# A change to a kernel

A Trainium2 kernel in raw Bass. Each change is traced through the code before it is run; then its result is given, and at the end why.

## The inputs

From the reference program:

~~~python
D_MODEL = 1024
BATCH = 1
SEQ = 512
DEPTH = 1
ATTN_HEADS = 8
ATTN_HEAD_DIM = 64
ATTN_WIDTH = ATTN_HEADS * ATTN_HEAD_DIM
HGRN_HEADS = 8
HGRN_HEAD_DIM = 64
HGRN_WIDTH = HGRN_HEADS * HGRN_HEAD_DIM
MIX_WIDTH = ATTN_WIDTH + HGRN_WIDTH
IN_SIZES = (ATTN_WIDTH, ATTN_WIDTH, ATTN_WIDTH, HGRN_WIDTH, HGRN_WIDTH, HGRN_WIDTH, HGRN_WIDTH)
IN_WIDTH = sum(IN_SIZES)
MOBA_BLOCK = 256
MOBA_TOPK = 3
Q_BLOCK = 64
HGRN_CHUNK = 64
N_BUCKETS = 32
MAX_DISTANCE = 128
N_GROUPS = 4
EXPERTS_PER_GROUP = 4
N_EXPERTS = N_GROUPS * EXPERTS_PER_GROUP
EXPERT_TOPK = 2
D_EXPERT = 512
LN_EPS = 1e-5
RMS_EPS = 1e-6
DEEPNORM_ALPHA = (2.0 * DEPTH) ** 0.25
DEEPNORM_BETA = (8.0 * DEPTH) ** -0.25
kernel_name = 'hybrid_moba_hgrn2_hiermoe_deepnorm'
_drawn_inputs = setup_inputs
def setup_inputs(seed: int = 0) -> dict:
    key = jax.random.key(seed)
    ks = jax.random.split(key, 20)
    f32 = jnp.float32
    nrm = lambda k, shape: jax.random.normal(k, shape, f32)
    beta = DEEPNORM_BETA
    col_scale = jnp.concatenate([jnp.full((s,), sc, f32) for s, sc in
                                 zip(IN_SIZES, (1.0, 1.0, beta, 1.0, 1.0, beta, 1.0))])
    return {
        'x': nrm(ks[0], (BATCH, SEQ, D_MODEL)),
        'w_in': nrm(ks[1], (DEPTH, D_MODEL, IN_WIDTH)) * D_MODEL ** -0.5 * col_scale,
        't5_bias': nrm(ks[2], (N_BUCKETS, ATTN_HEADS)) * 0.5,
        'hgrn_lb_logits': nrm(ks[3], (DEPTH + 1, HGRN_WIDTH)) * 0.5,
        'hgrn_norm_w': 1.0 + 0.01 * nrm(ks[4], (DEPTH, HGRN_WIDTH)),
        'w_o': nrm(ks[5], (DEPTH, MIX_WIDTH, D_MODEL)) * MIX_WIDTH ** -0.5 * beta,
        'ln1_g': 1.0 + 0.01 * nrm(ks[6], (DEPTH, D_MODEL)),
        'ln1_b': 0.01 * nrm(ks[7], (DEPTH, D_MODEL)),
        'w_group': nrm(ks[8], (DEPTH, D_MODEL, N_GROUPS)) * D_MODEL ** -0.5,
        'b_group': 0.01 * nrm(ks[9], (DEPTH, N_GROUPS)),
        'w_expert': nrm(ks[10], (DEPTH, N_GROUPS, D_MODEL, EXPERTS_PER_GROUP)) * D_MODEL ** -0.5,
        'b_expert': 0.01 * nrm(ks[11], (DEPTH, N_GROUPS, EXPERTS_PER_GROUP)),
        'w_gate': nrm(ks[12], (DEPTH, N_EXPERTS, D_MODEL, D_EXPERT)) * D_MODEL ** -0.5,
        'w_up': nrm(ks[13], (DEPTH, N_EXPERTS, D_MODEL, D_EXPERT)) * D_MODEL ** -0.5,
        'w_down': nrm(ks[14], (DEPTH, N_EXPERTS, D_EXPERT, D_MODEL)) * D_EXPERT ** -0.5 * beta,
        'ln2_g': 1.0 + 0.01 * nrm(ks[15], (DEPTH, D_MODEL)),
        'ln2_b': 0.01 * nrm(ks[16], (DEPTH, D_MODEL)),
    }
def setup_inputs(seed=0):
    import zlib
    import numpy as np
    out = dict(_drawn_inputs(seed))
    spreads = {}
    factors = {'t5_bias': 3.17,
     'hgrn_lb_logits': 2.69,
     'hgrn_norm_w': 8.0,
     'ln1_g': 4.435,
     'ln1_b': 4.144,
     'b_group': 8.0,
     'b_expert': 8.0,
     'ln2_g': 5.722,
     'ln2_b': 5.715}
    for name, (base, spread) in spreads.items():
        noise = np.random.default_rng([zlib.crc32(name.encode()), seed]).standard_normal(out[name].shape)
        drawn = base * np.exp(spread * noise) if base else spread * noise
        out[name] = jnp.asarray(drawn.astype(out[name].dtype))
    for name, factor in factors.items():
        out[name] = (out[name] * factor).astype(out[name].dtype)
    return out
~~~

## The kernel

This version passes the check below. Parts that the changes do not touch are left out, as marked.

~~~python
import math
from contextlib import ExitStack
import numpy as np
import concourse.bass as bass
from concourse import mybir
F32 = mybir.dt.float32
F32R = mybir.dt.float32r
I32 = mybir.dt.int32
U32 = mybir.dt.uint32
ALU = mybir.AluOpType
ACT = mybir.ActivationFunctionType
AX = mybir.AxisListType
P = 128
SEQ, D, WIDTH, HEADS, DH = 512, 1024, 512, 8, 64
T = SEQ // P
KD = D // P
PAIRS = HEADS // 2
CH = 64
NCH = SEQ // CH
N_BUCKETS, MAX_DISTANCE = 32, 128
NG, EPG, NE, DE = 4, 4, 16, 512
NL = NG + NE
LN_EPS, RMS_EPS = 1e-5, 1e-6
ALPHA = 2.0 ** 0.25
SCALE = DH ** -0.5
BIG = 1.0e30
STRIP = SEQ + P
F_FLOOR = 2.0 ** -63
CAP = 128
ROUNDS = SEQ // CAP - 1
OV_SLOTS = [0, 1, 2, 9, 10, 11]
PAD_PAIR = 4 * SEQ
UNIT = 2048
RING = 12
WBUF = 3
MIX_RING = 3
BLOCKS = [4, 3, 5, 6, 0, 1, 2]
WIN_UNITS = 2 * len(BLOCKS)
WO_UNITS = 4
MIX_UNITS = WIN_UNITS + WO_UNITS
LEVELS = [32, 16, 8, 4, 2, 1]
GROUPS = 4 * (1 + len(LEVELS))
C_ID, C_TRI, C_ONE = 0, P, 2 * P
C_MASK = 3 * P
C_SCAN = C_MASK + 64 * (1 + len(LEVELS))
C_W4 = C_SCAN + SEQ
C_E16 = C_W4 + 4
C_PAIR = C_E16 + NE
C_PAD = C_PAIR + 4 * T
NC = C_PAD + 2 * NE
# ... lines 51 to 77 left out
def build(nc, t, out):
    with ExitStack() as ctx:
        def sb(name, shape, dt=F32):
            return ctx.enter_context(nc.sbuf_tensor(name, shape, dt))
        def sem(name):
            return ctx.enter_context(nc.semaphore(name))
        def sems(name, n):
            return [sem(f"{name}{i}") for i in range(n)]
        x1_dram = nc.dram_tensor("x1_dram", (SEQ, D), F32).ap()
        pair_dram = nc.dram_tensor("pair_dram", (2 * SEQ, D), F32).ap()
        slot_dram = nc.dram_tensor("slot_dram", (SEQ * NE, 2), I32).ap()
        strip_dram = nc.dram_tensor("strip_dram", (HEADS, STRIP), F32).ap()
# ... lines 90 to 92 left out
        act_hi = sb("act_hi", [P, KD, SEQ], F32R)
        act_lo = sb("act_lo", [P, KD, SEQ], F32R)
        misc = sb("misc", [P, 5120])
        cst = sb("cst", [P, NC])
# ... lines 97 to 108 left out
        def flat(slot):
            return ring[:, slot, :]
        x_tok = ring[:, 10:12, :].rearrange("p a (b d) -> p (a b) d", d=D)
        hq = flat(3).rearrange("p (a s) -> p a s", a=PAIRS)
        hk = flat(4).rearrange("p (a s) -> p a s", a=PAIRS)
        hb = flat(5).rearrange("p (a s) -> p a s", a=PAIRS)
        wlev = [flat(7).rearrange("p (a s) -> p a s", a=PAIRS), flat(6).rearrange("p (a s) -> p a s", a=PAIRS)]
        qe = flat(8).rearrange("p (a s) -> p a s", a=PAIRS)
        logf = flat(9).rearrange("p (a s) -> p a s", a=PAIRS)
        ke_tok = flat(9).rearrange("p (i c) -> p i c", i=T)
        amat = flat(10).rearrange("p (g n) -> p g n", g=4)
        hv = flat(11).rearrange("p (i c) -> p i c", i=T)
        mix_r = flat(3).rearrange("p (i c) -> p i c", i=T)
        sq = flat(6)
        state = misc[:, 0:1024].rearrange("p (b a v) -> p b a v", b=2, a=PAIRS)
        gate = misc[:, 1024:3072].rearrange("p (i c) -> p i c", i=T)
        abd = misc[:, 3072:4096].rearrange("p (b i t) -> p b i t", b=2, i=T)
        aq = flat(5).rearrange("p (a s) -> p a s", a=PAIRS)
        ak = flat(6).rearrange("p (a s) -> p a s", a=PAIRS)
        av = flat(7).rearrange("p (i c) -> p i c", i=T)
        strips = ring[:, 8:10, :].rearrange("p a (h n) -> p (a h) n", n=SEQ)
        mix_a = misc[:, 1024:3072].rearrange("p (i c) -> p i c", i=T)
# ... lines 131 to 148 left out
        def o_off(i):
            return P * (i * (i + 1) // 2)
        def p_buf(h, i):
            return flat(10 + h % 2)[:, o_off(i):o_off(i) + P * (i + 1)]
        def pt_buf(h, i):
            if h % 2 == 0:
                return flat(4)[:, o_off(i):o_off(i) + P * (i + 1)]
            if i < 3:
                return flat(10)[:, 1280 + o_off(i):1280 + o_off(i) + P * (i + 1)]
            return flat(4)[:, 1280:1280 + P * (i + 1)]
        def f_pair(i):
            return flat(6 + i)
# ... lines 161 to 181 left out
        def rcol(*shape):
            n = int(np.prod(shape))
            v = rt[:, T * NE + r_at[0]:T * NE + r_at[0] + n]
            r_at[0] += n
            names = "abcd"[:len(shape)]
            return v.rearrange("p (%s) -> p %s" % (" ".join(names), " ".join(names)), **dict(zip(names, shape)))
# ... lines 188 to 192 left out
        psum = ctx.enter_context(nc.psum_tensor("psum", [P, 8, 512], F32))
        s_ident, s_const, s_x, s_lb, s_small = sem("s_ident"), sem("s_const"), sem("s_x"), sem("s_lb"), sem("s_small")
        s_raw = sems("s_raw", RING)
        s_hi, s_lo, s_used = sem("s_hi"), sem("s_lo"), sem("s_used")
        s_xt, s_xthi, s_xtlo = sem("s_xt"), sem("s_xthi"), sem("s_xtlo")
        s_evac = sem("s_evac")
        s_dve, s_act, s_pool = sem("s_dve"), sem("s_act"), sem("s_pool")
        s_lbready, s_lnf, s_kk, s_scan = sem("s_lbready"), sem("s_lnf"), sem("s_kk"), sem("s_scan")
        s_eb, s_d, s_ed, s_qe, s_ke = sem("s_eb"), sem("s_d"), sem("s_ed"), sem("s_qe"), sem("s_ke")
        s_w, s_zero = sem("s_w"), sem("s_zero")
        s_ket, s_ketok, s_kv, s_state = sem("s_ket"), sem("s_ketok"), sem("s_kv"), sem("s_state")
        s_prod, s_copied, s_abd, s_av = sem("s_prod"), sem("s_copied"), sem("s_abd"), sem("s_av")
        s_sq, s_ms, s_sqrt, s_r, s_gate = sem("s_sq"), sem("s_ms"), sem("s_sqrt"), sem("s_r"), sem("s_gate")
        s_tab, s_strip, s_stripsb, s_stripd, s_strips = sem("s_tab"), sem("s_strip"), sem("s_stripsb"), sem("s_stripd"), sem("s_strips")
        s_score, s_logit, s_prob, s_pt, s_ptsb, s_pv, s_mixa = sem("s_score"), sem("s_logit"), sem("s_prob"), sem("s_pt"), sem("s_ptsb"), sem("s_pv"), sem("s_mixa")
        s_mixt, s_mixthi, s_mixtlo = sem("s_mixt"), sem("s_mixthi"), sem("s_mixtlo")
        s_wo, s_xres, s_ln, s_lnw, s_var, s_std, s_x1 = sem("s_wo"), sem("s_xres"), sem("s_ln"), sem("s_lnw"), sem("s_var"), sem("s_std"), sem("s_x1")
        s_x1out, s_x1t, s_x1tsb, s_logits, s_wr = sem("s_x1out"), sem("s_x1t"), sem("s_x1tsb"), sem("s_logits"), sem("s_wr")
        s_abdfree, s_inter, s_mixr, s_flag = sem("s_abdfree"), sem("s_inter"), sem("s_mixr"), sem("s_flag")
        s_sel, s_lin, s_rexp, s_mask, s_pos, s_addr = sem("s_sel"), sem("s_lin"), sem("s_rexp"), sem("s_mask"), sem("s_pos"), sem("s_addr")
        s_pads, s_slotw, s_slots = sem("s_pads"), sem("s_slotw"), sem("s_slots")
        s_out, s_eps, s_x1n, s_rneed, s_memz, s_half = sem("s_out"), sem("s_eps"), sem("s_x1n"), sem("s_rneed"), sem("s_memz"), sem("s_half")
# ... lines 215 to 229 left out
        def bank(b, n=512):
            return psum[:, b, 0:n]
        def banks(b, n):
            return psum[:, b:b + n, :].rearrange("p b n -> p (b n)")
        def turned(ap):
            return ap.rearrange("p (n q) -> p n q", q=P)[:, :, ::-1]
# ... lines 236 to 238 left out
            def mixer_unit(u):
                if u >= MIX_RING:
                    sp.wait_ge(s_lo, u - MIX_RING + 1)
                dst = ring[:, u % MIX_RING, :]
                if u < WIN_UNITS:
                    k = 4 * (u % 2)
                    sp.dma_start(dst.rearrange("p (k n) -> p k n", k=4), w_in[:, k:k + 4, BLOCKS[u // 2], :]).then_inc(s_raw[u % MIX_RING], 16)
                else:
                    k = 2 * (u - WIN_UNITS)
                    sp.dma_start(dst.rearrange("p (k n) -> p k n", k=2), w_o[:, k:k + 2, :]).then_inc(s_raw[u % MIX_RING], 16)
# ... lines 249 to 274 left out
            def expert_unit(m, e_g, e_d, slot):
                kind, half = m
                src, e = {"g": (wg, e_g), "u": (wu, e_g), "d": (wd, e_d)}[kind]
                sp.dma_start(ring[:, slot, :], src[bass.ds(e, 1), :, half * UNIT:(half + 1) * UNIT].rearrange("a p n -> (a p) n")).then_inc(s_raw[slot], 16)
# ... lines 279 to 343 left out
        def _(pool):
# ... lines 345 to 347 left out
            pool.tensor_tensor(wlev[1].rearrange("p a (c s) -> p (a c) s", s=CH), b_ch,
                               b_ch[:, :, CH - 1:CH].broadcast_to((P, PAIRS * NCH, CH)), ALU.subtract).then_inc(s_d, 1)
            for l, m in enumerate(LEVELS):
                if l == 0:
                    pass
                elif l == 1:
                    pool.wait_ge(s_ket, T)
                else:
                    pool.wait_ge(s_prod, 4 * (l - 1) + 4)
                src = hb.rearrange("p a (n s) -> p (a n) s", s=2 * m)
                pool.tensor_tensor(wlev[l % 2].rearrange("p a (n s) -> p (a n) s", s=2 * m), src,
                                   src[:, :, m - 1:m].broadcast_to((P, SEQ * PAIRS // (2 * m), 2 * m)),
                                   ALU.subtract).then_inc(s_d, 1)
                if l == 1:
# ... lines 362 to 384 left out
            def gather(e):
                if e >= 2:
                    pool.wait_ge(s_et, e - 1)
                pool.indirect_dma_start(out=xg[:, e % 2, :], out_offset=None, in_=x1_dram,
                                        in_offset=bass.IndirectOffsetOnAxis(ap=slots[:, e, 0:1].bitcast(U32), axis=0)).then_inc(s_xg[e % 2], 16)
# ... lines 390 to 418 left out
        def _(pe):
            def three(dst, lh, ll, rh, rl, first, last, done=None):
                pe.matmul(dst, lh, rh, start=first, stop=False, skip_group_check=True)
                pe.matmul(dst, lh, rl, start=False, stop=False, skip_group_check=True)
                return pe.matmul(dst, ll, rh, start=False, stop=last, skip_group_check=True)
# ... lines 424 to 429 left out
            def project(n):
                base = 4 * (n % 2)
                by_channel = BLOCKS[n] in (0, 1, 3, 4)
                for u in (2 * n, 2 * n + 1):
                    pe.wait_ge(s_lo, u + 1)
                    w = u % WBUF
                    for kk in range(4):
                        k = 4 * (u % 2) + kk
                        if n == 0:
                            pe.wait_ge(s_xtlo, max(k + 1, 4))
                        for j in range(4):
                            ws = slice(kk * WIDTH + j * P, kk * WIDTH + (j + 1) * P)
                            wr_ = slice(kk * WIDTH, (kk + 1) * WIDTH)
                            ts = slice(j * P, (j + 1) * P)
                            first, last = k == 0, k == KD - 1
                            if by_channel:
                                ins = three(bank(base + j), w_hi[:, w, ws], w_lo[:, w, ws], act_hi[:, k, :], act_lo[:, k, :], first, last)
                            else:
                                ins = three(bank(base + j), act_hi[:, k, ts], act_lo[:, k, ts], w_hi[:, w, wr_], w_lo[:, w, wr_], first, last)
                    ins.then_inc(s_used, 1)
# ... lines 450 to 469 left out
            def products(g):
                lev, q = g // 4, g % 4
                pg, par = q // 2, q % 2
                rows = slice(64 * par, 64 * par + 64)
                if g >= 2:
                    pe.wait_ge(s_copied, g - 1)
                for hh2 in range(2):
                    a = 2 * pg + hh2
                    for c in range(NCH):
                        cs = slice(c * CH, (c + 1) * CH)
                        if lev == 0:
                            lhs, rhs = hk[rows, a, cs], hq[rows, a, cs]
                        else:
                            lhs = rhs = wlev[(lev - 1) % 2][rows, a, cs]
                        o = psum[64 * (c % 2):64 * (c % 2) + 64, g % 2, hh2 * 256 + (c // 2) * CH:hh2 * 256 + (c // 2 + 1) * CH]
                        last = pe.matmul(o, lhs, rhs, start=(hh2 == 0 and c < 2), stop=True, skip_group_check=True)
                last.then_inc(s_prod, 1)
            pe.wait_ge(s_evac, 4)
            pe.wait_ge(s_qe, 1)
            pe.wait_ge(s_zero, 1)
            for c in range(NCH):
                rows = slice(64 * (c % 2), 64 * (c % 2) + 64)
                if c < NCH - 1:
                    if c == 0:
                        pe.wait_ge(s_ketok, T)
                    if c >= 2:
                        pe.wait_ge(s_state, c - 1)
                    for a in range(PAIRS):
                        last = pe.matmul(psum[:, 2 + c % 2, a * P:(a + 1) * P], ke_tok[rows, c // 2, a * P:(a + 1) * P],
                                         hv[rows, c // 2, a * P:(a + 1) * P], start=(a == 0), stop=True, skip_group_check=True)
                    last.then_inc(s_kv, 1)
                if c == 4:
                    pe.wait_ge(s_w, 1)
                products(c)
                if c >= 1:
                    pe.wait_ge(s_state, c)
                for a in range(PAIRS):
                    last = pe.matmul(psum[rows, 4 + c // 2, a * P:(a + 1) * P], qe[:, a, c * CH:(c + 1) * CH],
                                     state[:, c % 2, a, :], start=(a == 0), stop=False, skip_group_check=True)
                last.then_inc(s_inter, 1)
            for g in range(8, GROUPS):
                if g % 4 == 0:
                    pe.wait_ge(s_w, g // 4)
                products(g)
            for h in range(HEADS):
                pe.wait_ge(s_abd, h + 1)
                for i in range(T):
                    last = pe.matmul(psum[:, 4 + i, h * DH:(h + 1) * DH], abd[:, h % 2, i, :], hv[:, i, h * DH:(h + 1) * DH],
                                     start=False, stop=(h == HEADS - 1), skip_group_check=True)
                    if h == HEADS - 1:
                        last.then_inc(s_av, 1)
                if h < HEADS - 1:
                    last.then_inc(s_abdfree, 1)
            pe.wait_ge(s_copied, GROUPS)
            project(4)
            pe.wait_ge(s_r, T)
            project(5)
            pe.wait_ge(s_evac, 5)
            project(6)
            pe.wait_ge(s_evac, 7)
            NU = HEADS * T
            def scores(n):
                h, i = n // T, n % T
                rows = slice(64 * (h % 2), 64 * (h % 2) + 64)
                if n >= 2:
                    pe.wait_ge(s_logit, n - 1)
                pe.matmul(psum[:, 4 + n % 2, 0:P * (i + 1)], aq[rows, h // 2, i * P:(i + 1) * P], ak[rows, h // 2, 0:P * (i + 1)],
                          start=True, stop=True).then_inc(s_score, 1)
            def probs_t(n):
                h, i = n // T, n % T
                pe.wait_ge(s_prob, n + 1)
                if n >= 2:
                    pe.wait_ge(s_ptsb, n - 1)
                for j in range(i + 1):
                    last = pe.transpose(psum[:, 6 + n % 2, j * P:(j + 1) * P], p_buf(h, i)[:, j * P:(j + 1) * P], ident)
                last.then_inc(s_pt, 1)
            def values(n):
                h, i = n // T, n % T
                pe.wait_ge(s_ptsb, n + 1)
                for j in range(i + 1):
                    last = pe.matmul(psum[:, i, h * DH:(h + 1) * DH], pt_buf(h, i)[:, j * P:(j + 1) * P], av[:, j, h * DH:(h + 1) * DH],
                                     start=(j == 0), stop=(j == i), skip_group_check=True)
                last.then_inc(s_pv, 1)
# ... lines 553 to 606 left out
            def transpose_x(e, b):
                pe.wait_ge(s_xg[b], 8 * (e - b) + 16)
                if not (isinstance(e, int) and e == 0):
                    pe.wait_ge(s_etlo, e)
                for k in range(KD):
                    last = pe.transpose(psum[:, k // 4, (k % 4) * P:(k % 4 + 1) * P], xg[:, b, k::KD], ident)
                last.then_inc(s_et, 1)
            def in_unit(dst, b, half, v0, j):
                pe.wait_ge(s_lo, MIX_UNITS + v0 + 1 + 12 * j)
                w = v0 % WBUF
                for kk in range(4):
                    k = 4 * half + kk
                    xs = slice(k * P, (k + 1) * P)
                    ws = slice(kk * DE, (kk + 1) * DE)
                    last = three(bank(dst), e_hi[:, b, xs], e_lo[:, b, xs], w_hi[:, w, ws], w_lo[:, w, ws], k == 0, k == KD - 1)
                last.then_inc(s_used, 1)
            def transpose_h(s):
                pe.wait_ge(s_h, s)
                for c in range(4):
                    last = pe.transpose(psum[:, 4, c * P:(c + 1) * P], hh[:, c::4], ident)
                last.then_inc(s_ht, 1)
            def down_unit(half, v0, j):
                pe.wait_ge(s_lo, MIX_UNITS + v0 + 1 + 12 * j)
                w = v0 % WBUF
                for cc in range(2):
                    c = 2 * half + cc
                    hs = slice(c * P, (c + 1) * P)
                    for dhalf in range(2):
                        ws = slice(cc * D + dhalf * 512, cc * D + dhalf * 512 + 512)
                        last = three(bank(5 + dhalf), h_hi[:, hs], h_lo[:, hs], w_hi[:, w, ws], w_lo[:, w, ws], c == 0, c == 3)
                last.then_inc(s_used, 1)
# ... lines 638 to 699 left out
        def _(act):
            def hi(u):
                act.wait_ge(s_raw[u % MIX_RING], 16 * (u // MIX_RING) + 16)
                if u >= WBUF:
                    act.wait_ge(s_used, u - WBUF + 1)
                act.activation(w_hi[:, u % WBUF, :], ring[:, u % MIX_RING, :], ACT.Copy).then_inc(s_hi, 1)
            hi(0)
            for k in range(KD):
                act.wait_ge(s_xt, k + 1)
                act.activation(act_hi[:, k, :], bank(k), ACT.Copy).then_inc(s_xthi, 1)
            act.wait_ge(s_lbready, 1)
            act.activation(lbe, lbe, ACT.Exp).then_inc(s_lnf, 1)
            for u in range(1, 4):
                hi(u)
            for half in range(2):
                act.wait_ge(s_strip, half + 1)
# ... lines 716 to 738 left out
            def level(l):
                m = LEVELS[l]
                act.wait_ge(s_d, l + 2)
                v = flat([7, 6][l % 2]).rearrange("p (n s) -> p n s", s=2 * m)
                act.activation(v[:, :, 0:m], v[:, :, 0:m], ACT.Exp, scale=-1.0).then_inc(s_ed, 1)
                act.activation(v[:, :, m:2 * m], v[:, :, m:2 * m], ACT.Exp).then_inc(s_ed, 1)
            level(0)
# ... lines 746 to 752 left out
                act.activation(ke_tok[:, i, :], bank(2 + i % 2), ACT.Copy).then_inc(s_ketok, 1)
            for l in range(1, len(LEVELS)):
                level(l)
            act.wait_ge(s_copied, GROUPS)
            act.wait_ge(s_zero, 2)
            for h in range(HEADS):
                a, par = h // 2, h % 2
                if h >= 2:
                    act.wait_ge(s_abdfree, h - 1)
                for c in range(2):
                    rows = slice(64 * c, 64 * c + 64)
                    src = amat[rows, 2 * (a // 2) + par, (a % 2) * 256:(a % 2) * 256 + 256].rearrange("p (i t) -> p i t", i=T)
                    last = act.activation(abd[rows, h % 2, :, 64 * c:64 * c + 64], src, ACT.Copy)
                    if c == 0:
                        last.then_inc(s_act, 1)
                last.then_inc(s_abd, 1)
            for i in range(T):
                act.wait_ge(s_av, i + 1)
                if i >= 1:
# ... lines 772 to 774 left out
            act.activation(rs, ms, ACT.Sqrt).then_inc(s_sqrt, 1)
            hi(11)
            act.wait_ge(s_used, 10)
            act.activation(flat(5).rearrange("p (n q) -> p n q", q=P), turned(banks(0, 4)), ACT.Copy, scale=-SCALE).then_inc(s_evac, 1)
            hi(12)
            hi(13)
            act.wait_ge(s_used, 12)
            act.wait_ge(s_ms, T + 1)
            act.activation(flat(6), banks(4, 4), ACT.Copy).then_inc(s_evac, 1)
            hi(14)
            hi(15)
            act.wait_ge(s_used, 14)
            act.activation(flat(7), banks(0, 4), ACT.Copy).then_inc(s_evac, 1)
            hi(16)
            NU = HEADS * T
            def probs(n):
                h, i = n // T, n % T
                act.wait_ge(s_logit, n + 1)
                act.activation(p_buf(h, i), p_buf(h, i), ACT.Exp, scale=-1.0, bias=nmax[:, n:n + 1], accum_out=psums[:, n:n + 1]).then_inc(s_prob, 1)
            def pt_copy(n):
                h, i = n // T, n % T
                act.wait_ge(s_pt, n + 1)
                if h >= 2:
                    act.wait_ge(s_pv, n - 2 * T + 1)
                act.activation(pt_buf(h, i), psum[:, 6 + n % 2, 0:P * (i + 1)], ACT.Copy).then_inc(s_ptsb, 1)
# ... lines 800 to 810 left out
            def ehi(v0, j):
                slot = (v0 + 3) % RING
                before = 1 + v0 // RING + (MIX_UNITS // MIX_RING if slot < MIX_RING else 0)
                act.wait_ge(s_raw[slot], 16 * before + 16 * j)
                act.wait_ge(s_used, MIX_UNITS + v0 - WBUF + 1 + 12 * j)
                act.activation(w_hi[:, v0 % WBUF, :], ring[:, slot, :], ACT.Copy).then_inc(s_hi, 1)
# ... lines 817 to 819 left out
            def x1t_copy(i):
                act.wait_ge(s_x1t, i + 1)
                if i >= 2:
                    act.wait_ge(s_logits, i - 1)
                act.activation(misc[:, (i % 2) * D:(i % 2) * D + D], banks(2 * i, 2), ACT.Copy).then_inc(s_x1tsb, 1)
# ... lines 825 to 837 left out
            def xt_hi(e, b):
                act.wait_ge(s_et, e + 1)
                act.activation(e_hi[:, b, :], banks(0, 2), ACT.Copy).then_inc(s_ethi, 1)
            def silu(e, v0, j):
                act.wait_ge(s_used, MIX_UNITS + v0 + 12 * j)
                act.activation(gs, bank(2), ACT.Silu).then_inc(s_silu, 1)
            def ht_hi(s):
                act.wait_ge(s_ht, s)
                act.activation(h_hi, bank(4), ACT.Copy).then_inc(s_hthi, 1)
            def y_out(e, b, v0, j):
                act.wait_ge(s_used, MIX_UNITS + v0 + 12 * j)
                if not (isinstance(e, int) and e < 2):
                    act.wait_ge(s_yout[b], 8 * (e - b))
                act.activation(yb[:, b, :], banks(5, 2), ACT.Copy).then_inc(s_y, 1)
# ... lines 852 to 901 left out
        def _(dve):
            links = [0]
            def link(ins):
                links[0] += 1
                ins.then_inc(s_dve, 1)
                dve.wait_ge(s_dve, links[0])
            def lo(u):
                dve.wait_ge(s_hi, u + 1)
                if u >= WBUF:
                    dve.wait_ge(s_used, u - WBUF + 1)
                dve.tensor_tensor(w_lo[:, u % WBUF, :], ring[:, u % MIX_RING, :], w_hi[:, u % WBUF, :].bitcast(F32), ALU.subtract).then_inc(s_lo, 1)
            dve.memset(tab[N_BUCKETS:N_BUCKETS + 1, :], -BIG).then_inc(s_flag, 1)
            dve.memset(eps_ln, LN_EPS).then_inc(s_eps, 1)
            dve.memset(eps_rms, RMS_EPS).then_inc(s_eps, 1)
            dve.wait_ge(s_lb, 16)
            link(dve.tensor_tensor(lbm, lb2[:, 0, :], lb2[:, 1, :], ALU.max))
            dve.tensor_tensor(lbe[:, 0, :], lb2[:, 0, :], lbm, ALU.subtract)
            dve.tensor_tensor(lbe[:, 1, :], lb2[:, 1, :], lbm, ALU.subtract).then_inc(s_lbready, 1)
            lo(0)
            for k in range(KD):
                dve.wait_ge(s_xthi, k + 1)
                dve.tensor_tensor(act_lo[:, k, :], bank(k), act_hi[:, k, :].bitcast(F32), ALU.subtract).then_inc(s_xtlo, 1)
            dve.wait_ge(s_lnf, 1)
            link(dve.tensor_tensor(lbs, lbe[:, 0, :], lbe[:, 1, :], ALU.add))
            link(dve.reciprocal(lbs, lbs))
            link(dve.tensor_tensor(lb, lbe[:, 0, :], lbs, ALU.mult))
            link(dve.tensor_scalar(lb, lb, F_FLOOR, None, ALU.max))
            link(dve.tensor_scalar(oml, lb, -1.0, 1.0, ALU.mult, ALU.add))
            dve.tensor_scalar(noml, oml, -1.0, None, ALU.mult).then_inc(s_lbready, 1)
            lo(1)
            lo(2)
            lo(3)
            lo(4)
# ... lines 935 to 947 left out
            dve.wait_ge(s_kk, PAIRS)
            dve.tensor_tensor(flat(6), flat(6), flat(4), ALU.mult).then_inc(s_ke, 1)
            lo(7)
            dve.wait_ge(s_stripd, 16)
            dve.memset(misc[:, 0:1024], 0.0).then_inc(s_zero, 1)
            dve.memset(flat(10), 0.0).then_inc(s_memz, 1)
            dve.memset(misc[:, 3072:4096], 0.0).then_inc(s_zero, 1)
            lo(8)
            def level(l):
                m = LEVELS[l]
                dve.wait_ge(s_ed, 2 * l + 3)
                view = lambda f: f.rearrange("p (n s) -> p n s", s=2 * m)
                v, k, q = view(flat([7, 6][l % 2])), view(flat(4)), view(flat(3))
                dve.tensor_tensor(v[:, :, 0:m], v[:, :, 0:m], k[:, :, 0:m], ALU.mult).then_inc(s_half, 1)
                dve.tensor_tensor(v[:, :, m:2 * m], v[:, :, m:2 * m], q[:, :, m:2 * m], ALU.mult).then_inc(s_w, 1)
            def keep(g):
                lev = g // 4
                dve.wait_ge(s_prod, g + 1)
                if g == 0:
                    dve.wait_ge(s_memz, 1)
                if lev > 0:
                    dve.wait_ge(s_copied, g - 3)
                mask = cst[:, C_MASK + 64 * lev:C_MASK + 64 * lev + 64].bitcast(U32).rearrange("p (a t) -> p a t", a=1).broadcast_to((P, 8, 64))
                dve.copy_predicated(amat[:, g % 4, :].rearrange("p (n t) -> p n t", t=64), mask,
                                    bank(g % 2).rearrange("p (n t) -> p n t", t=64)).then_inc(s_copied, 1)
            level(0)
            lo(9)
            lo(10)
            dve.wait_ge(s_eb, 2)
            dve.wait_ge(s_zero, 2)
            for c in range(NCH):
                keep(c)
                if c < NCH - 1:
                    dve.wait_ge(s_kv, c + 1)
                    if c >= 1:
                        dve.wait_ge(s_inter, c)
# ... lines 984 to 996 left out
                    ins.then_inc(s_state, 1)
                    dve.wait_ge(s_state, c + 1)
                    dve.wait_ge(s_st2, c + 1)
            level(1)
            for g in range(8, GROUPS):
                if g % 4 == 0 and g // 4 < len(LEVELS):
                    level(g // 4)
                keep(g)
            for i in range(T):
                dve.wait_ge(s_sq, i + 1)
                dve.tensor_reduce(ms[:, 8 * i:8 * i + 8], sq[:, 0:512].rearrange("p (h v) -> p h v", v=DH), AX.X, ALU.add).then_inc(s_ms, 1)
# ... lines 1008 to 1016 left out
            for i in range(T):
                dve.wait_ge(s_r, i + 1)
                dve.tensor_tensor(mix_r[:, i, :], mix_r[:, i, :], gate[:, i, :], ALU.mult).then_inc(s_mixr, 1)
            for u in range(11, 17):
                lo(u)
            NU = HEADS * T
            dve.wait_ge(s_strips, 16 * HEADS)
            dve.wait_ge(s_evac, 7)
            for n in range(NU):
                h, i = n // T, n % T
                dve.wait_ge(s_score, n + 1)
# ... lines 1028 to 1046 left out
            def elo(v0, j):
                slot = (v0 + 3) % RING
                dve.wait_ge(s_hi, MIX_UNITS + v0 + 1 + 12 * j)
                dve.wait_ge(s_used, MIX_UNITS + v0 - WBUF + 1 + 12 * j)
                dve.tensor_tensor(w_lo[:, v0 % WBUF, :], ring[:, slot, :], w_hi[:, v0 % WBUF, :].bitcast(F32), ALU.subtract).then_inc(s_lo, 1)
# ... lines 1052 to 1055 left out
            def shift_scale(i):
                link(dve.reciprocal(rstd[:, i:i + 1], rstd[:, i:i + 1]))
                return dve.scalar_tensor_tensor(out=nmr[:, i:i + 1], in0=mv[:, i, 0:1], scalar=-1.0, in1=rstd[:, i:i + 1], op0=ALU.mult, op1=ALU.mult)
            def stats(x, i):
                for half in range(2):
                    dve.bn_stats(bst[:, i, half, :], x[:, 512 * half:512 * half + 512]).then_inc(s_bn, 1)
            def routed(i):
                dve.wait_ge(s_logits, i + 1)
                dve.tensor_tensor(r_l[:, i, :], psum[:, 2 * i, 0:NL], rbias, ALU.add).then_inc(s_lin, 1)
# ... lines 1065 to 1090 left out
            def bc(ap, n):
                return ap.broadcast_to((P, T, n))
# ... lines 1093 to 1098 left out
            def first_max(e, hot, top):
                link(dve.tensor_reduce(top, e, AX.X, ALU.max))
                link(dve.tensor_tensor(hot, e, bc(top, 4), ALU.is_equal))
                link(dve.tensor_tensor(hot, hot, bc(w4, 4), ALU.mult))
                link(dve.tensor_reduce(r_m, hot, AX.X, ALU.max))
                link(dve.tensor_tensor(hot, hot, bc(r_m, 4), ALU.is_equal))
# ... lines 1105 to 1142 left out
            def xt_lo(e, b):
                dve.wait_ge(s_ethi, e + 1)
                dve.tensor_tensor(e_lo[:, b, :], banks(0, 2), e_hi[:, b, :].bitcast(F32), ALU.subtract).then_inc(s_etlo, 1)
            def hidden(e, v0, j):
                dve.wait_ge(s_used, MIX_UNITS + v0 + 12 * j)
                dve.wait_ge(s_silu, e + 1)
                dve.tensor_tensor(hh, bank(3), gs, ALU.mult).then_inc(s_h, 1)
# ... lines 1150 to 1206 left out
SHAPES = {
# ... lines 1208 to 1211 left out
def kernel(**inputs):
# ... lines 1213 to 1219 left out
    for n, a in laid.items():
        arrays["in_" + n] = a
        t[n] = nc.dram_tensor("in_" + n, a.shape, mybir.dt.from_np(a.dtype), kind="ExternalInput").ap()
    out = nc.dram_tensor("out", (SEQ, D), F32, kind="ExternalOutput").ap()
# ... lines 1224 to 1226 left out
~~~

## The check

Each version is built for the chip and then run in the instruction-level simulator with its race detector on. The run must end, and the outputs must be finite and agree with the reference within bounds. A version can fail by a data race, a semaphore race, a deadlock, NaN or inf, wrong values, a read of memory that it has not written, or a refusal by the build. The simulator fills memory that was never written with NaN and refuses most reads of bytes that still belong to an earlier tile. The race detector takes semaphore waits and drains, with what follows from them, as order. Queue order serves between TensorE's matmuls and transposes, except in the row-tile case below; on another engine it does not order a compute instruction's write after an earlier compute instruction's read, whatever the distance. It also counts as data races, when nothing orders them, two engines on one PSUM bank and 32-partition quadrant, reads included; two matmuls from different row tiles of one tiling mode into one bank and quadrant; and two Pool instructions in which different Q7 cores both read or both write the same 16 partitions, the cores being counted from each operand's start partition. A wait on an engine's compute instruction covers its earlier compute instructions. Most reads of SBUF or PSUM bytes last written under another tensor's name are refused, padding included.

## Change 1, to the kernel above

~~~diff
--- before.py
+++ after.py
@@ -34,11 +34,12 @@
 RING = 12
 WBUF = 3
 MIX_RING = 3
-BLOCKS = [4, 3, 5, 6, 0, 1, 2]
+BLOCKS = [4, 3, 5, 6, 0, 2, 1]
 WIN_UNITS = 2 * len(BLOCKS)
 WO_UNITS = 4
 MIX_UNITS = WIN_UNITS + WO_UNITS
 LEVELS = [32, 16, 8, 4, 2, 1]
+LEVEL_SLOTS = [7, 6, 8, 9, 7, 6]
 GROUPS = 4 * (1 + len(LEVELS))
 C_ID, C_TRI, C_ONE = 0, P, 2 * P
 C_MASK = 3 * P
@@ -112,7 +113,7 @@
         hq = flat(3).rearrange("p (a s) -> p a s", a=PAIRS)
         hk = flat(4).rearrange("p (a s) -> p a s", a=PAIRS)
         hb = flat(5).rearrange("p (a s) -> p a s", a=PAIRS)
-        wlev = [flat(7).rearrange("p (a s) -> p a s", a=PAIRS), flat(6).rearrange("p (a s) -> p a s", a=PAIRS)]
+        wlev = [flat(n).rearrange("p (a s) -> p a s", a=PAIRS) for n in LEVEL_SLOTS]
         qe = flat(8).rearrange("p (a s) -> p a s", a=PAIRS)
         logf = flat(9).rearrange("p (a s) -> p a s", a=PAIRS)
         ke_tok = flat(9).rearrange("p (i c) -> p i c", i=T)
@@ -122,9 +123,9 @@
         sq = flat(6)
         state = misc[:, 0:1024].rearrange("p (b a v) -> p b a v", b=2, a=PAIRS)
         gate = misc[:, 1024:3072].rearrange("p (i c) -> p i c", i=T)
-        abd = misc[:, 3072:4096].rearrange("p (b i t) -> p b i t", b=2, i=T)
         aq = flat(5).rearrange("p (a s) -> p a s", a=PAIRS)
-        ak = flat(6).rearrange("p (a s) -> p a s", a=PAIRS)
+        aq_hi, aq_lo = act_hi[:, 4:8, :], act_lo[:, 4:8, :]
+        ak_hi, ak_lo = act_hi[:, 0:4, :], act_lo[:, 0:4, :]
         av = flat(7).rearrange("p (i c) -> p i c", i=T)
         strips = ring[:, 8:10, :].rearrange("p a (h n) -> p (a h) n", n=SEQ)
         mix_a = misc[:, 1024:3072].rearrange("p (i c) -> p i c", i=T)
@@ -196,19 +197,19 @@
         s_hi, s_lo, s_used = sem("s_hi"), sem("s_lo"), sem("s_used")
         s_xt, s_xthi, s_xtlo = sem("s_xt"), sem("s_xthi"), sem("s_xtlo")
         s_evac = sem("s_evac")
-        s_dve, s_act, s_pool = sem("s_dve"), sem("s_act"), sem("s_pool")
+        s_dve, s_pool = sem("s_dve"), sem("s_pool")
         s_lbready, s_lnf, s_kk, s_scan = sem("s_lbready"), sem("s_lnf"), sem("s_kk"), sem("s_scan")
         s_eb, s_d, s_ed, s_qe, s_ke = sem("s_eb"), sem("s_d"), sem("s_ed"), sem("s_qe"), sem("s_ke")
         s_w, s_zero = sem("s_w"), sem("s_zero")
         s_ket, s_ketok, s_kv, s_state = sem("s_ket"), sem("s_ketok"), sem("s_kv"), sem("s_state")
-        s_prod, s_copied, s_abd, s_av = sem("s_prod"), sem("s_copied"), sem("s_abd"), sem("s_av")
+        s_prod, s_copied, s_qkhi, s_qklo, s_av = sem("s_prod"), sem("s_copied"), sem("s_qkhi"), sem("s_qklo"), sem("s_av")
         s_sq, s_ms, s_sqrt, s_r, s_gate = sem("s_sq"), sem("s_ms"), sem("s_sqrt"), sem("s_r"), sem("s_gate")
         s_tab, s_strip, s_stripsb, s_stripd, s_strips = sem("s_tab"), sem("s_strip"), sem("s_stripsb"), sem("s_stripd"), sem("s_strips")
         s_score, s_logit, s_prob, s_pt, s_ptsb, s_pv, s_mixa = sem("s_score"), sem("s_logit"), sem("s_prob"), sem("s_pt"), sem("s_ptsb"), sem("s_pv"), sem("s_mixa")
         s_mixt, s_mixthi, s_mixtlo = sem("s_mixt"), sem("s_mixthi"), sem("s_mixtlo")
         s_wo, s_xres, s_ln, s_lnw, s_var, s_std, s_x1 = sem("s_wo"), sem("s_xres"), sem("s_ln"), sem("s_lnw"), sem("s_var"), sem("s_std"), sem("s_x1")
         s_x1out, s_x1t, s_x1tsb, s_logits, s_wr = sem("s_x1out"), sem("s_x1t"), sem("s_x1tsb"), sem("s_logits"), sem("s_wr")
-        s_abdfree, s_inter, s_mixr, s_flag = sem("s_abdfree"), sem("s_inter"), sem("s_mixr"), sem("s_flag")
+        s_inter, s_mixr, s_flag = sem("s_inter"), sem("s_mixr"), sem("s_flag")
         s_sel, s_lin, s_rexp, s_mask, s_pos, s_addr = sem("s_sel"), sem("s_lin"), sem("s_rexp"), sem("s_mask"), sem("s_pos"), sem("s_addr")
         s_pads, s_slotw, s_slots = sem("s_pads"), sem("s_slotw"), sem("s_slots")
         s_out, s_eps, s_x1n, s_rneed, s_memz, s_half = sem("s_out"), sem("s_eps"), sem("s_x1n"), sem("s_rneed"), sem("s_memz"), sem("s_half")
@@ -348,14 +349,16 @@
             pool.tensor_tensor(wlev[1].rearrange("p a (c s) -> p (a c) s", s=CH), b_ch,
                                b_ch[:, :, CH - 1:CH].broadcast_to((P, PAIRS * NCH, CH)), ALU.subtract).then_inc(s_d, 1)
             for l, m in enumerate(LEVELS):
-                if l == 0:
-                    pass
-                elif l == 1:
+                if l == 1:
                     pool.wait_ge(s_ket, T)
-                else:
-                    pool.wait_ge(s_prod, 4 * (l - 1) + 4)
+                elif l == 2:
+                    pool.wait_ge(s_inter, NCH)
+                elif l == 3:
+                    pool.wait_ge(s_kv, NCH - 1)
+                elif l >= 4:
+                    pool.wait_ge(s_prod, 4 * (l - 4) + 8)
                 src = hb.rearrange("p a (n s) -> p (a n) s", s=2 * m)
-                pool.tensor_tensor(wlev[l % 2].rearrange("p a (n s) -> p (a n) s", s=2 * m), src,
+                pool.tensor_tensor(wlev[l].rearrange("p a (n s) -> p (a n) s", s=2 * m), src,
                                    src[:, :, m - 1:m].broadcast_to((P, SEQ * PAIRS // (2 * m), 2 * m)),
                                    ALU.subtract).then_inc(s_d, 1)
                 if l == 1:
@@ -473,6 +476,7 @@
                 rows = slice(64 * par, 64 * par + 64)
                 if g >= 2:
                     pe.wait_ge(s_copied, g - 1)
+                w = CH if lev == 0 else CH // 2
                 for hh2 in range(2):
                     a = 2 * pg + hh2
                     for c in range(NCH):
@@ -480,8 +484,10 @@
                         if lev == 0:
                             lhs, rhs = hk[rows, a, cs], hq[rows, a, cs]
                         else:
-                            lhs = rhs = wlev[(lev - 1) % 2][rows, a, cs]
-                        o = psum[64 * (c % 2):64 * (c % 2) + 64, g % 2, hh2 * 256 + (c // 2) * CH:hh2 * 256 + (c // 2 + 1) * CH]
+                            m = LEVELS[lev - 1]
+                            lhs = wlev[lev - 1][rows, a, cs]
+                            rhs = lhs.rearrange("p (n s) -> p n s", s=2 * m)[:, :, m:2 * m]
+                        o = psum[64 * (c % 2):64 * (c % 2) + 64, g % 2, hh2 * 4 * w + (c // 2) * w:hh2 * 4 * w + (c // 2 + 1) * w]
                         last = pe.matmul(o, lhs, rhs, start=(hh2 == 0 and c < 2), stop=True, skip_group_check=True)
                 last.then_inc(s_prod, 1)
             pe.wait_ge(s_evac, 4)
@@ -494,47 +500,53 @@
                         pe.wait_ge(s_ketok, T)
                     if c >= 2:
                         pe.wait_ge(s_state, c - 1)
-                    for a in range(PAIRS):
-                        last = pe.matmul(psum[:, 2 + c % 2, a * P:(a + 1) * P], ke_tok[rows, c // 2, a * P:(a + 1) * P],
-                                         hv[rows, c // 2, a * P:(a + 1) * P], start=(a == 0), stop=True, skip_group_check=True)
+                    for h in range(HEADS):
+                        out_rows, hs = slice(64 * (h % 2), 64 * (h % 2) + 64), slice(h * DH, (h + 1) * DH)
+                        last = pe.matmul(psum[out_rows, 2 + c % 2, hs], ke_tok[rows, c // 2, hs], hv[rows, c // 2, hs],
+                                         start=(h < 2), stop=True, skip_group_check=True)
                     last.then_inc(s_kv, 1)
                 if c == 4:
                     pe.wait_ge(s_w, 1)
                 products(c)
                 if c >= 1:
                     pe.wait_ge(s_state, c)
-                for a in range(PAIRS):
-                    last = pe.matmul(psum[rows, 4 + c // 2, a * P:(a + 1) * P], qe[:, a, c * CH:(c + 1) * CH],
-                                     state[:, c % 2, a, :], start=(a == 0), stop=False, skip_group_check=True)
+                for h in range(HEADS):
+                    in_rows, a = slice(64 * (h % 2), 64 * (h % 2) + 64), h // 2
+                    last = pe.matmul(psum[rows, 4 + c // 2, h * DH:(h + 1) * DH], qe[in_rows, a, c * CH:(c + 1) * CH],
+                                     state[in_rows, c % 2, a, in_rows], start=(h == 0), stop=False, skip_group_check=True)
                 last.then_inc(s_inter, 1)
             for g in range(8, GROUPS):
                 if g % 4 == 0:
                     pe.wait_ge(s_w, g // 4)
                 products(g)
-            for h in range(HEADS):
-                pe.wait_ge(s_abd, h + 1)
-                for i in range(T):
-                    last = pe.matmul(psum[:, 4 + i, h * DH:(h + 1) * DH], abd[:, h % 2, i, :], hv[:, i, h * DH:(h + 1) * DH],
-                                     start=False, stop=(h == HEADS - 1), skip_group_check=True)
-                    if h == HEADS - 1:
-                        last.then_inc(s_av, 1)
-                if h < HEADS - 1:
-                    last.then_inc(s_abdfree, 1)
+            pe.wait_ge(s_copied, GROUPS)
+            for i in range(T):
+                for h in range(HEADS):
+                    a, par = h // 2, h % 2
+                    for c in range(2):
+                        rows = slice(64 * c, 64 * c + 64)
+                        at = (a % 2) * 256 + i * CH
+                        last = pe.matmul(psum[rows, 4 + i, h * DH:(h + 1) * DH], amat[rows, 2 * (a // 2) + par, at:at + CH],
+                                         hv[rows, i, h * DH:(h + 1) * DH], start=False, stop=(h == HEADS - 1), skip_group_check=True)
+                last.then_inc(s_av, 1)
             pe.wait_ge(s_copied, GROUPS)
             project(4)
             pe.wait_ge(s_r, T)
             project(5)
             pe.wait_ge(s_evac, 5)
             project(6)
-            pe.wait_ge(s_evac, 7)
+            pe.wait_ge(s_evac, 6)
             NU = HEADS * T
             def scores(n):
                 h, i = n // T, n % T
                 rows = slice(64 * (h % 2), 64 * (h % 2) + 64)
                 if n >= 2:
                     pe.wait_ge(s_logit, n - 1)
-                pe.matmul(psum[:, 4 + n % 2, 0:P * (i + 1)], aq[rows, h // 2, i * P:(i + 1) * P], ak[rows, h // 2, 0:P * (i + 1)],
-                          start=True, stop=True).then_inc(s_score, 1)
+                if n % (2 * T) == 0:
+                    pe.wait_ge(s_qklo, 2 * (h // 2) + 2)
+                qs, ks = slice(i * P, (i + 1) * P), slice(0, P * (i + 1))
+                three(psum[:, 4 + n % 2, ks], aq_hi[rows, h // 2, qs], aq_lo[rows, h // 2, qs], ak_hi[rows, h // 2, ks], ak_lo[rows, h // 2, ks],
+                      True, True).then_inc(s_score, 1)
             def probs_t(n):
                 h, i = n // T, n % T
                 pe.wait_ge(s_prob, n + 1)
@@ -546,6 +558,8 @@
             def values(n):
                 h, i = n // T, n % T
                 pe.wait_ge(s_ptsb, n + 1)
+                if n == 0:
+                    pe.wait_ge(s_qklo, 2 * PAIRS)
                 for j in range(i + 1):
                     last = pe.matmul(psum[:, i, h * DH:(h + 1) * DH], pt_buf(h, i)[:, j * P:(j + 1) * P], av[:, j, h * DH:(h + 1) * DH],
                                      start=(j == 0), stop=(j == i), skip_group_check=True)
@@ -707,9 +721,10 @@
             for k in range(KD):
                 act.wait_ge(s_xt, k + 1)
                 act.activation(act_hi[:, k, :], bank(k), ACT.Copy).then_inc(s_xthi, 1)
+            hi(1)
             act.wait_ge(s_lbready, 1)
             act.activation(lbe, lbe, ACT.Exp).then_inc(s_lnf, 1)
-            for u in range(1, 4):
+            for u in range(2, 4):
                 hi(u)
             for half in range(2):
                 act.wait_ge(s_strip, half + 1)
@@ -739,7 +754,7 @@
             def level(l):
                 m = LEVELS[l]
                 act.wait_ge(s_d, l + 2)
-                v = flat([7, 6][l % 2]).rearrange("p (n s) -> p n s", s=2 * m)
+                v = flat(LEVEL_SLOTS[l]).rearrange("p (n s) -> p n s", s=2 * m)
                 act.activation(v[:, :, 0:m], v[:, :, 0:m], ACT.Exp, scale=-1.0).then_inc(s_ed, 1)
                 act.activation(v[:, :, m:2 * m], v[:, :, m:2 * m], ACT.Exp).then_inc(s_ed, 1)
             level(0)
@@ -753,19 +768,6 @@
                 act.activation(ke_tok[:, i, :], bank(2 + i % 2), ACT.Copy).then_inc(s_ketok, 1)
             for l in range(1, len(LEVELS)):
                 level(l)
-            act.wait_ge(s_copied, GROUPS)
-            act.wait_ge(s_zero, 2)
-            for h in range(HEADS):
-                a, par = h // 2, h % 2
-                if h >= 2:
-                    act.wait_ge(s_abdfree, h - 1)
-                for c in range(2):
-                    rows = slice(64 * c, 64 * c + 64)
-                    src = amat[rows, 2 * (a // 2) + par, (a % 2) * 256:(a % 2) * 256 + 256].rearrange("p (i t) -> p i t", i=T)
-                    last = act.activation(abd[rows, h % 2, :, 64 * c:64 * c + 64], src, ACT.Copy)
-                    if c == 0:
-                        last.then_inc(s_act, 1)
-                last.then_inc(s_abd, 1)
             for i in range(T):
                 act.wait_ge(s_av, i + 1)
                 if i >= 1:
@@ -775,16 +777,17 @@
             act.activation(rs, ms, ACT.Sqrt).then_inc(s_sqrt, 1)
             hi(11)
             act.wait_ge(s_used, 10)
-            act.activation(flat(5).rearrange("p (n q) -> p n q", q=P), turned(banks(0, 4)), ACT.Copy, scale=-SCALE).then_inc(s_evac, 1)
+            act.activation(aq.rearrange("p a (i q) -> p (a i) q", q=P), turned(banks(0, 4)), ACT.Copy, scale=-SCALE).then_inc(s_evac, 1)
             hi(12)
             hi(13)
             act.wait_ge(s_used, 12)
-            act.wait_ge(s_ms, T + 1)
-            act.activation(flat(6), banks(4, 4), ACT.Copy).then_inc(s_evac, 1)
+            act.activation(flat(7), banks(4, 4), ACT.Copy).then_inc(s_evac, 1)
             hi(14)
             hi(15)
             act.wait_ge(s_used, 14)
-            act.activation(flat(7), banks(0, 4), ACT.Copy).then_inc(s_evac, 1)
+            for a in range(PAIRS):
+                act.activation(ak_hi[:, a, :], bank(a), ACT.Copy).then_inc(s_qkhi, 1)
+                act.activation(aq_hi[:, a, :], aq[:, a, :], ACT.Copy).then_inc(s_qkhi, 1)
             hi(16)
             NU = HEADS * T
             def probs(n):
@@ -913,14 +916,15 @@
             dve.memset(tab[N_BUCKETS:N_BUCKETS + 1, :], -BIG).then_inc(s_flag, 1)
             dve.memset(eps_ln, LN_EPS).then_inc(s_eps, 1)
             dve.memset(eps_rms, RMS_EPS).then_inc(s_eps, 1)
+            lo(0)
+            for k in range(KD):
+                dve.wait_ge(s_xthi, k + 1)
+                dve.tensor_tensor(act_lo[:, k, :], bank(k), act_hi[:, k, :].bitcast(F32), ALU.subtract).then_inc(s_xtlo, 1)
             dve.wait_ge(s_lb, 16)
             link(dve.tensor_tensor(lbm, lb2[:, 0, :], lb2[:, 1, :], ALU.max))
             dve.tensor_tensor(lbe[:, 0, :], lb2[:, 0, :], lbm, ALU.subtract)
             dve.tensor_tensor(lbe[:, 1, :], lb2[:, 1, :], lbm, ALU.subtract).then_inc(s_lbready, 1)
-            lo(0)
-            for k in range(KD):
-                dve.wait_ge(s_xthi, k + 1)
-                dve.tensor_tensor(act_lo[:, k, :], bank(k), act_hi[:, k, :].bitcast(F32), ALU.subtract).then_inc(s_xtlo, 1)
+            lo(1)
             dve.wait_ge(s_lnf, 1)
             link(dve.tensor_tensor(lbs, lbe[:, 0, :], lbe[:, 1, :], ALU.add))
             link(dve.reciprocal(lbs, lbs))
@@ -928,7 +932,6 @@
             link(dve.tensor_scalar(lb, lb, F_FLOOR, None, ALU.max))
             link(dve.tensor_scalar(oml, lb, -1.0, 1.0, ALU.mult, ALU.add))
             dve.tensor_scalar(noml, oml, -1.0, None, ALU.mult).then_inc(s_lbready, 1)
-            lo(1)
             lo(2)
             lo(3)
             lo(4)
@@ -948,16 +951,14 @@
             dve.wait_ge(s_kk, PAIRS)
             dve.tensor_tensor(flat(6), flat(6), flat(4), ALU.mult).then_inc(s_ke, 1)
             lo(7)
-            dve.wait_ge(s_stripd, 16)
             dve.memset(misc[:, 0:1024], 0.0).then_inc(s_zero, 1)
             dve.memset(flat(10), 0.0).then_inc(s_memz, 1)
-            dve.memset(misc[:, 3072:4096], 0.0).then_inc(s_zero, 1)
             lo(8)
             def level(l):
                 m = LEVELS[l]
                 dve.wait_ge(s_ed, 2 * l + 3)
                 view = lambda f: f.rearrange("p (n s) -> p n s", s=2 * m)
-                v, k, q = view(flat([7, 6][l % 2])), view(flat(4)), view(flat(3))
+                v, k, q = view(flat(LEVEL_SLOTS[l])), view(flat(4)), view(flat(3))
                 dve.tensor_tensor(v[:, :, 0:m], v[:, :, 0:m], k[:, :, 0:m], ALU.mult).then_inc(s_half, 1)
                 dve.tensor_tensor(v[:, :, m:2 * m], v[:, :, m:2 * m], q[:, :, m:2 * m], ALU.mult).then_inc(s_w, 1)
             def keep(g):
@@ -967,16 +968,26 @@
                     dve.wait_ge(s_memz, 1)
                 if lev > 0:
                     dve.wait_ge(s_copied, g - 3)
-                mask = cst[:, C_MASK + 64 * lev:C_MASK + 64 * lev + 64].bitcast(U32).rearrange("p (a t) -> p a t", a=1).broadcast_to((P, 8, 64))
-                dve.copy_predicated(amat[:, g % 4, :].rearrange("p (n t) -> p n t", t=64), mask,
-                                    bank(g % 2).rearrange("p (n t) -> p n t", t=64)).then_inc(s_copied, 1)
+                mask = cst[:, C_MASK + 64 * lev:C_MASK + 64 * lev + 64].bitcast(U32)
+                if lev == 0:
+                    dst = amat[:, g % 4, :].rearrange("p (n t) -> p n t", t=CH)
+                    dve.copy_predicated(dst, mask.rearrange("p (a t) -> p a t", a=1).broadcast_to((P, 8, CH)),
+                                        bank(g % 2).rearrange("p (n t) -> p n t", t=CH)).then_inc(s_copied, 1)
+                else:
+                    m = LEVELS[lev - 1]
+                    dst = amat[:, g % 4, :].rearrange("p (n b t) -> p n b t", n=8, t=2 * m)[:, :, :, m:2 * m]
+                    mask = mask.rearrange("p (a b t) -> p a b t", a=1, t=2 * m)[:, :, :, m:2 * m]
+                    dve.copy_predicated(dst, mask.broadcast_to((P, 8, CH // (2 * m), m)),
+                                        bank(g % 2, 256).rearrange("p (n b t) -> p n b t", n=8, t=m)).then_inc(s_copied, 1)
             level(0)
             lo(9)
             lo(10)
             dve.wait_ge(s_eb, 2)
-            dve.wait_ge(s_zero, 2)
+            dve.wait_ge(s_zero, 1)
             for c in range(NCH):
                 keep(c)
+                if c == 3:
+                    level(1)
                 if c < NCH - 1:
                     dve.wait_ge(s_kv, c + 1)
                     if c >= 1:
@@ -997,11 +1008,10 @@
                     ins.then_inc(s_state, 1)
                     dve.wait_ge(s_state, c + 1)
                     dve.wait_ge(s_st2, c + 1)
-            level(1)
             for g in range(8, GROUPS):
-                if g % 4 == 0 and g // 4 < len(LEVELS):
+                keep(g)
+                if g % 4 == 1 and g // 4 < len(LEVELS):
                     level(g // 4)
-                keep(g)
             for i in range(T):
                 dve.wait_ge(s_sq, i + 1)
                 dve.tensor_reduce(ms[:, 8 * i:8 * i + 8], sq[:, 0:512].rearrange("p (h v) -> p h v", v=DH), AX.X, ALU.add).then_inc(s_ms, 1)
@@ -1017,11 +1027,17 @@
             for i in range(T):
                 dve.wait_ge(s_r, i + 1)
                 dve.tensor_tensor(mix_r[:, i, :], mix_r[:, i, :], gate[:, i, :], ALU.mult).then_inc(s_mixr, 1)
-            for u in range(11, 17):
+            lo(11)
+            for u in range(12, 16):
                 lo(u)
+            for a in range(PAIRS):
+                dve.wait_ge(s_qkhi, 2 * a + 1)
+                dve.tensor_tensor(ak_lo[:, a, :], bank(a), ak_hi[:, a, :].bitcast(F32), ALU.subtract).then_inc(s_qklo, 1)
+                dve.wait_ge(s_qkhi, 2 * a + 2)
+                dve.tensor_tensor(aq_lo[:, a, :], aq[:, a, :], aq_hi[:, a, :].bitcast(F32), ALU.subtract).then_inc(s_qklo, 1)
+            lo(16)
             NU = HEADS * T
             dve.wait_ge(s_strips, 16 * HEADS)
-            dve.wait_ge(s_evac, 7)
             for n in range(NU):
                 h, i = n // T, n % T
                 dve.wait_ge(s_score, n + 1)
~~~

### Trace

1. The hunks, in order.
 - Constants: `BLOCKS` ends `0, 2, 1`, and `LEVEL_SLOTS = [7, 6, 8, 9, 7, 6]` is new.
 - Views: `wlev` becomes six views. `abd` and `ak` go. `aq_hi/lo` and `ak_hi/lo` lie over `act_hi/lo`.
 - Semaphores: `s_act`, `s_abd`, `s_abdfree` go. `s_qkhi`, `s_qklo` come.
 - Pool: new waits per level before writing slots 8, 9, 7, 6.
 - PE `products`: rhs is half width, output `w` = 32, banks 0 and 1.
 - PE kv: per head, banks 2 and 3.
 - PE inter: per head, banks 4 to 7, operands `qe` and `state`.
 - PE intra: `amat` direct, banks 4 to 7.
 - PE `scores`/`values`: three-pass scores, waits on `s_qklo`, and `s_evac` 6.
 - ACT: `hi(1)` earlier, level slots, abd copies removed, V evacuated to slot 7, `s_qkhi` increments.
 - DVE: `lo(0)` and `act_lo` earlier, `s_stripd` wait and second zero memset removed, `keep` half width, `level(l)` moved, `aq_lo`/`ak_lo` produced.

2. `BLOCKS`. Unit 12 and 13 are now block 2, which is V. `by_channel` is false for 2 and true for 1, so K comes by channel in n=6. n=5 uses base 4, n=6 base 0. ACT evacuates `banks(4, 4)` to `flat(7)` = `av`, and K is read from `bank(a)`, a = 0..3. The names match.

3. Pool level slots. Does l=2 overwrite `qe` (slot 8) too soon? `pool.wait_ge(s_inter, NCH)` = 8 follows the last inter matmul. Does l=3 overwrite `ke_tok` (slot 9)? `s_kv` 7 is the last kv batch. l=4 reuses slot 7, read by products 4..7, and waits `s_prod` 8. l=5 reuses slot 6, read by products 8..11, and waits 12. The counts hold.

4. Can the levels deadlock? DVE runs `level(1)` after `keep(3)` and needs `s_ed` 5. ACT `level(1)` needs `s_d` 3, which Pool gives after `s_ket` 4, and none of that needs a later keep. `keep(9)` then `level(2)` gives the third `s_w`, which `products(12)` awaits as `s_w` 3. Products 10 and 11 need `s_copied` 9 and 10, and `keep(9)` makes 10. `level(5)` follows `keep(21)` and needs Pool l=5 at `s_prod` 12, long passed. No cycle.

5. `products`. `par` = g % 2 and the bank is g % 2, so bank 0 only sees row tile 0 and bank 1 only row tile 64. Outputs for lev>0 fill columns hh2*128 + (c//2)*32, which ends at 256, and `keep` reads `bank(g % 2, 256)` as eight runs of 32. For m=16, rhs is [64, 2, 16] and the output 32 columns. The element counts agree, and the destination picks `m:2 * m` of the same blocks. `start` for c=0 and c=1 of hh2=0 clears both 64-partition halves of the bank. The layout closes.

6. kv batch. For c=0, lhs and rhs sit on rows 0:64, and outputs alternate between partitions 0:64 and 64:128 of bank 2. For c=1 it is rows 64:128 and bank 3. One bank therefore sees one row tile. `start=(h < 2)` clears each half once. Off-diagonal blocks are no longer written. The state update lies in omitted lines. The old inter matmul contracted all 128 rows of `state`, which gives the right per-head result only if the off-diagonals stay zero, so that update kept to diagonal blocks.

7. Inter batch. The lines are `in_rows, a = slice(64 * (h % 2), 64 * (h % 2) + 64), h // 2` and `pe.matmul(psum[rows, 4 + c // 2, h * DH:(h + 1) * DH], qe[in_rows, ...], state[in_rows, c % 2, a, in_rows], start=(h == 0), ...)`. First trip, c=0:
 - h=0: operands on partitions 0:64, output partitions 0:64 of bank 4, columns 0:64.
 - h=1: operands on partitions 64:128, output partitions 0:64 of bank 4, columns 64:128.
 Is anything between them? The loop over h holds no wait. Only the last matmul has `then_inc(s_inter, 1)`. Both are K=64, M=64, so they are one tiling mode, at array positions (0, 0) and (64, 0): different row tiles into bank 4, quadrants 0 and 1.

8. Does queue order or disjoint columns save it? The Trainium skill's PSUM page says that different row tiles may not access one bank at the same time and that software must synchronise them. It reports a collision error measured for two TensorE writes from different row tiles in one bank and quadrant. The check likewise excepts row tiles from queue order and counts this pair as a race. The columns are disjoint, but the rule goes by bank and quadrant. A middle trip, c=4, does the same in bank 6, and the last, c=7, in bank 7 on partitions 64:128. The old code used all 128 rows (`qe[:, a, ...]`), so there was one row tile. h=0's `start=True` also clears bits over the quadrants that h=1 writes, so order matters to the data as well. The race exists on every schedule.

9. Intra batch. `amat[rows, ...]` with rows 64c writes `psum[rows, 4 + i]`: row tile 0 goes to partitions 0:64 and row tile 64 to 64:128, so each quadrant meets one row tile. Against the earlier inter writes, `pe.wait_ge(s_copied, GROUPS)` implies the products after them completed. This batch is clean within itself.

10. Scores. `rows` alternates per h. n=4 (row tile 64, bank 4) follows n=2 with `s_logit` 3, so row tiles are separated. The three passes of one call share a tile. For h=0, `s_qklo` 2 covers `ak_lo[0]` and `aq_lo[0]`; h=2 waits 4. `s_evac` 6 covers the read of banks 4 to 7. The `values` calls start writing bank 0 only after `s_qklo` 8, which covers the ACT and DVE reads of banks 0..3.

11. `aq_hi` overwrites `act_hi[:, 4:8]` after `s_used` 14, the last read by `project(6)`. `flat(7)` for V is last read by products lev 5, before `s_used` 12. The removed `s_ms` wait guarded `flat(6)`, no longer written there.

12. The removed `s_stripd` wait guarded memsets of `misc` and slot 10. Where the strip staging lies is left out, as are some of the waits on `s_evac`. These stay open and do not carry the verdict.

13. Weighing. Operand shapes such as [64, n, m] against a flat output could be refused by the build, but no printed line shows it. The levels, kv, intra and QK split close. The inter batch has row tiles 0 and 64 writing one bank and quadrant with nothing between, at c=0, h=0 and h=1. The forecast is a data race reported there.

Verdict before the run: it fails with a data race (chance of passing: 5 in 100).

### Result

The version failed with a data race.

~~~text
PsumBankConflict: PSUM bank conflict (core 0): PE WRITE(psum) and the earlier PE WRITE(psum) both use PSUM bank 4, partitions 0-31, and nothing orders them: the earlier instruction is PE instruction #459 and engine PE is only synchronized with PE instructions through #434. PSUM collision: two Tensor Engine matmuls from different row tiles (stationary operands at SBUF partitions 0 and 64, tiling mode 64x64) write the same PSUM bank quadrant (partitions 0-63 and 0-63) without ordering. The PE array runs different row tiles of one tiling mode concurrently; on trn2 this is NRT error 1004 (PSUM_COLLISION) at 4 or more fp32 columns per matmul and silently wrong sums at 1-2 columns.
Prior Instruction I-1081 :  PE Matmult out=[dt.float32@psum_set+2048:[[4096, 64], [1, 64]]] in=[dt.float32@misc_set:[[5120, 64], [1, 64]], dt.float32@ring_set+16384:[[24576, 64], [1, 64]]] start_tensor_calc=True stop_tensor_calc=False tile_size=(64, 64) tile_position=(0, 0) 
Current Instruction I-1082 :  PE Matmult out=[dt.float32@psum_set+2112:[[4096, 64], [1, 64]]] in=[dt.float32@misc_set+327744:[[5120, 64], [1, 64]], dt.float32@ring_set+1589248:[[24576, 64], [1, 64]]] start_tensor_calc=False stop_tensor_calc=False tile_size=(64, 64) tile_position=(64, 0) 
~~~

## Trying a fix

Steps 7 and 8 found this fault. Prior I-1081 and current I-1082 are the `c == 0` inter matmuls of `h == 0` and `h == 1`: stationary partitions 0 and 64, both into bank 4, partitions 0-63. A repair must use one row tile there; contracting all 128 rows does, since `state` starts zeroed and likely keeps zero off-diagonal blocks.

~~~diff
--- before.py
+++ after.py
@@ -511,8 +511,7 @@
                 if c >= 1:
                     pe.wait_ge(s_state, c)
-                for h in range(HEADS):
-                    in_rows, a = slice(64 * (h % 2), 64 * (h % 2) + 64), h // 2
-                    last = pe.matmul(psum[rows, 4 + c // 2, h * DH:(h + 1) * DH], qe[in_rows, a, c * CH:(c + 1) * CH],
-                                     state[in_rows, c % 2, a, in_rows], start=(h == 0), stop=False, skip_group_check=True)
+                for a in range(PAIRS):
+                    last = pe.matmul(psum[rows, 4 + c // 2, a * P:(a + 1) * P], qe[:, a, c * CH:(c + 1) * CH],
+                                     state[:, c % 2, a, :], start=(a == 0), stop=False, skip_group_check=True)
                 last.then_inc(s_inter, 1)
             for g in range(8, GROUPS):
~~~

Every inter matmul of a chunk now has one full-height row tile, so queue order serves within its bank. The four pairs still cover 512 columns, and `s_inter` still counts eight. `memset(misc[:, 0:1024], 0.0)` zeroes both state buffers, and the update likely writes diagonal blocks only. The hidden risk is later: strips load into slots 8 and 9, now also level buffers, and left-out transposes may reuse `act_hi`. Their waits are unseen, so a pass is likely but not sure. Chance of passing: 72 in 100.

The patched version passed the check.

The pass confirms that one row tile per inter batch clears the race, and that the zero off-diagonal blocks of `state`, a guess at left-out lines, agree with the values checked. The feared second fault over slots 8 and 9 or `act_hi` did not show. The patch cures the fault and gives up only the per-head inter matmuls; the rest of the change stays. The text before the run says that a repair must use one row tile there, which is too strict: waiting for the earlier matmul at each change of row tile within a bank would also order the writes. The patched version was not run on a chip.

## Why change 1 failed

The PSUM page of the Trainium skill and the check agree on the rule: different row tiles of one tiling mode may not write one bank and quadrant unordered, even at disjoint columns. Before the change, full-height operands gave one row tile, where queue order between TensorE matmuls is enough. A chip would be harmed: the page measured error 1004 at four or more fp32 columns, and these matmuls write 64. This kernel was not run on a chip.

The trace in hindsight. The forecast before the run was right and reached by the real cause. Step 7 decided it by placing the two row tiles in one bank, and step 8 ruled out queue order and disjoint columns.

One sentence proves false, without bearing on the verdict: step 2 says that units 12 and 13 are block 2, V. By `BLOCKS[u // 2]` units 10 and 11 (n=5) are V, and 12 and 13 (n=6) are block 1, K, as the rest of that step has it.

Step 6 inferred the diagonal-only `state` update from partly omitted lines, and step 12 left its doubts open. The patched version keeps the head-wise kv and intra batches, the half-width `products` and `keep`, the removed `s_stripd` wait and the split scores. For the check, its pass settles the build doubt of step 13 and the doubts of step 12. It settles nothing about the chip.

To carry over. When a full-height matmul is split into per-head halves of its contraction rows, list for each PSUM bank and quadrant the start partitions of the operands that feed it. Two different row tiles of one tiling mode there need an order between them, such as a wait for the first one's completion; neither queue order nor disjoint columns will do.
